# A change to a kernel

A Trainium2 kernel in Tile. Each change is traced through the code before it is run; then its result is given, and at the end why.

## The reference

~~~python
import jax, jax.numpy as jnp
from jax import lax
import numpy as np
D_MODEL = 1024
BATCH = 1
SEQ = 1024
DEPTH = 1
GRID_W = 64
CTX_LEN = 256
D_MIX = D_MODEL
D_ATTN = D_MIX // 2
D_CONV = D_MIX - D_ATTN
HEAD_DIM = 64
N_HEADS = D_ATTN // HEAD_DIM
WIN_H = 8
WIN_W = 16
CONV_K = 3
ROPE_THETA = 10000.0
RMS_EPS = 1e-6
SPLIT_POINTS = (D_ATTN, 2 * D_ATTN, 3 * D_ATTN, 4 * D_ATTN,
                4 * D_ATTN + D_CONV, 4 * D_ATTN + 2 * D_CONV, 4 * D_ATTN + 3 * D_CONV)
D_IN = 4 * D_ATTN + 4 * D_CONV
kernel_name = "hybrid_natten_shortconv_dit_block"
def rmsnorm(x, g):
    xf = x.astype(jnp.float32)
    y = xf * lax.rsqrt(jnp.mean(xf * xf, axis=-1, keepdims=True) + RMS_EPS)
    return (y * g.astype(jnp.float32)).astype(x.dtype)
def adaln(cond, w_ada, b_ada):
    m = jax.nn.silu(cond) @ w_ada + b_ada
    return jnp.split(m, 3, axis=-1)
def heads(t):
    return t.reshape(*t.shape[:-1], N_HEADS, HEAD_DIM)
def axial_rope(t, n_cols):
    S = t.shape[1]
    nf = HEAD_DIM // 4
    inv = ROPE_THETA ** (-jnp.arange(nf, dtype=jnp.float32) / nf)
    pos = jnp.arange(S, dtype=jnp.int32)
    row = (pos // n_cols).astype(jnp.float32)
    col = (pos % n_cols).astype(jnp.float32)
    ang = jnp.stack([row[:, None] * inv, col[:, None] * inv], axis=1)
    cos = jnp.cos(ang)[:, None, :, None, :]
    sin = jnp.sin(ang)[:, None, :, None, :]
    tf = t.astype(jnp.float32).reshape(*t.shape[:-1], 2, 2, nf)
    rot = jnp.stack([-tf[..., 1, :], tf[..., 0, :]], axis=-2)
    return (tf * cos + rot * sin).reshape(t.shape).astype(t.dtype)
def neighbourhood_attention(q, k, v, kc, vc, rpb):
    Bn, S, H, Dh = q.shape
    rows = S // GRID_W
    wh = min(WIN_H, rows)
    scale = Dh ** -0.5
    q_plain = q.reshape(Bn, rows, GRID_W, H, Dh)
    q_rot = axial_rope(q, GRID_W).reshape(Bn, rows, GRID_W, H, Dh)
    k_rot = axial_rope(k, GRID_W).reshape(Bn, rows, GRID_W, H, Dh)
    v_g = v.reshape(Bn, rows, GRID_W, H, Dh)
    qi = jnp.arange(rows)
    row_start = jnp.clip(qi - wh // 2, 0, rows - wh)
    row_idx = row_start[:, None] + jnp.arange(wh)[None, :]
    k_rows = k_rot[:, row_idx]
    v_rows = v_g[:, row_idx]
    cols = jnp.arange(GRID_W)
    col_start = jnp.clip(cols - WIN_W // 2, 0, GRID_W - WIN_W)
    col_valid = (cols[None, :] >= col_start[:, None]) & (cols[None, :] < col_start[:, None] + WIN_W)
    dr = row_idx - qi[:, None] + (WIN_H - 1)
    dc = jnp.clip(cols[None, :] - cols[:, None] + (WIN_W - 1), 0, 2 * WIN_W - 2)
    bias = rpb[:, dr[:, None, :, None], dc[None, :, None, :]].astype(jnp.float32)
    s_lat = jnp.einsum('biqhd,birkhd->bhiqrk', q_rot, k_rows,
                       preferred_element_type=jnp.float32) * scale + bias
    s_lat = jnp.where(col_valid[:, None, :], s_lat, -jnp.inf)
    s_ctx = jnp.einsum('biqhd,blhd->bhiql', q_plain, kc,
                       preferred_element_type=jnp.float32) * scale
    n_lat = wh * GRID_W
    s = jnp.concatenate([s_lat.reshape(*s_lat.shape[:4], n_lat), s_ctx], axis=-1)
    p = jax.nn.softmax(s, axis=-1).astype(v.dtype)
    p_lat = p[..., :n_lat].reshape(s_lat.shape)
    p_ctx = p[..., n_lat:]
    o = (jnp.einsum('bhiqrk,birkhd->biqhd', p_lat, v_rows)
         + jnp.einsum('bhiql,blhd->biqhd', p_ctx, vc))
    return o.reshape(Bn, S, H * Dh)
def context_attention(qc, kc, vc):
    Bn, L, H, Dh = qc.shape
    s = jnp.einsum('blhd,bmhd->bhlm', qc, kc, preferred_element_type=jnp.float32) * (Dh ** -0.5)
    p = jax.nn.softmax(s, axis=-1).astype(vc.dtype)
    return jnp.einsum('bhlm,bmhd->blhd', p, vc).reshape(Bn, L, H * Dh)
def centred_short_conv(u, w, b):
    L = u.shape[1]
    pad = CONV_K // 2
    up = jnp.pad(u, ((0, 0), (pad, pad), (0, 0)))
    y = b
    for i in range(CONV_K):
        y = y + up[:, i:i + L] * w[i]
    return y
def gated_short_conv(u, bg, cg, zc, conv_w, conv_b):
    return bg * centred_short_conv(cg * u, conv_w, conv_b) * jax.nn.silu(zc)
def hybrid_layer(x, ctx, c, c_ctx, w_ada, b_ada, norm_g, w_in, q_norm_g, k_norm_g,
                 rpb, conv_w, conv_b, w_out, update_ctx):
    shift, scale, gate = adaln(c, w_ada, b_ada)
    shift_c, scale_c, gate_c = adaln(c_ctx, w_ada, b_ada)
    h = rmsnorm(x, norm_g) * (1 + scale[:, None]) + shift[:, None]
    hc = rmsnorm(ctx, norm_g) * (1 + scale_c) + shift_c
    q, k, v, za, u, bg, cg, zc = jnp.split(h @ w_in, SPLIT_POINTS, axis=-1)
    q = rmsnorm(heads(q), q_norm_g)
    k = rmsnorm(heads(k), k_norm_g)
    if update_ctx:
        qc, kc, vc, zac, uc, bgc, cgc, zcc = jnp.split(hc @ w_in, SPLIT_POINTS, axis=-1)
    else:
        kc, vc = jnp.split(hc @ w_in[:, D_ATTN:3 * D_ATTN], 2, axis=-1)
    kc = rmsnorm(heads(kc), k_norm_g)
    vc = heads(vc)
    attn = neighbourhood_attention(q, k, heads(v), kc, vc, rpb) * jax.nn.silu(za)
    conv = gated_short_conv(u, bg, cg, zc, conv_w, conv_b)
    x_new = x + gate[:, None] * (jnp.concatenate([attn, conv], axis=-1) @ w_out)
    if update_ctx:
        qc = rmsnorm(heads(qc), q_norm_g)
        attn_c = context_attention(qc, kc, vc) * jax.nn.silu(zac)
        conv_c = gated_short_conv(uc, bgc, cgc, zcc, conv_w, conv_b)
        ctx_new = ctx + gate_c * (jnp.concatenate([attn_c, conv_c], axis=-1) @ w_out)
    else:
        ctx_new = ctx
    return x_new, ctx_new
def setup_inputs(seed: int = 0) -> dict:
    key = jax.random.key(seed)
    ks = jax.random.split(key, 14)
    f32 = jnp.float32
    x = jax.random.normal(ks[0], (BATCH, SEQ, D_MODEL), f32)
    c = jax.random.normal(ks[1], (BATCH, D_MODEL), f32)
    ctx = jax.random.normal(ks[2], (BATCH, CTX_LEN, D_MODEL), f32)
    c_ctx = jax.random.normal(ks[3], (D_MODEL,), f32)
    w_ada = jax.random.normal(ks[4], (DEPTH, D_MODEL, 3 * D_MODEL), f32) * (0.5 * D_MODEL ** -0.5)
    b_ada = jax.random.normal(ks[5], (DEPTH, 3 * D_MODEL), f32) * 0.01
    norm_g = 1.0 + 0.1 * jax.random.normal(ks[6], (DEPTH, D_MODEL), f32)
    w_in = jax.random.normal(ks[7], (DEPTH, D_MODEL, D_IN), f32) * D_MODEL ** -0.5
    q_norm_g = 1.0 + 0.1 * jax.random.normal(ks[8], (DEPTH, HEAD_DIM), f32)
    k_norm_g = 1.0 + 0.1 * jax.random.normal(ks[9], (DEPTH, HEAD_DIM), f32)
    rpb = 0.1 * jax.random.normal(ks[10], (DEPTH, N_HEADS, 2 * WIN_H - 1, 2 * WIN_W - 1), f32)
    conv_w = jax.random.normal(ks[11], (DEPTH, CONV_K, D_CONV), f32) * CONV_K ** -0.5
    conv_b = 0.01 * jax.random.normal(ks[12], (DEPTH, D_CONV), f32)
    w_out = jax.random.normal(ks[13], (DEPTH, D_MIX, D_MODEL), f32) * D_MIX ** -0.5
    return {"x": x, "c": c, "ctx": ctx, "c_ctx": c_ctx, "w_ada": w_ada, "b_ada": b_ada,
            "norm_g": norm_g, "w_in": w_in, "q_norm_g": q_norm_g, "k_norm_g": k_norm_g,
            "rpb": rpb, "conv_w": conv_w, "conv_b": conv_b, "w_out": w_out}
def reference(x, c, ctx, c_ctx, w_ada, b_ada, norm_g, w_in, q_norm_g, k_norm_g,
              rpb, conv_w, conv_b, w_out):
    for l in range(DEPTH):
        x, ctx = hybrid_layer(x, ctx, c, c_ctx, w_ada[l], b_ada[l], norm_g[l], w_in[l],
                              q_norm_g[l], k_norm_g[l], rpb[l], conv_w[l], conv_b[l], w_out[l],
                              update_ctx=(l < DEPTH - 1))
    return x
_drawn_inputs = setup_inputs
def setup_inputs(seed=0):
    import zlib
    import numpy as np
    out = dict(_drawn_inputs(seed))
    spreads = {}
    factors = {'ctx': 6.223,
     'b_ada': 7.052,
     'q_norm_g': 8.0,
     'k_norm_g': 8.0,
     'rpb': 50.423,
     'conv_b': 36.693}
    for name, (base, spread) in spreads.items():
        noise = np.random.default_rng([zlib.crc32(name.encode()), seed]).standard_normal(out[name].shape)
        drawn = base * np.exp(spread * noise) if base else spread * noise
        out[name] = __import__('jax').numpy.asarray(drawn.astype(out[name].dtype))
    for name, factor in factors.items():
        out[name] = (out[name] * factor).astype(out[name].dtype)
    return out
~~~

## The kernel

This version passes the check below. Parts that the changes do not touch are left out, as marked.

~~~python
from contextlib import ExitStack
import numpy as np
import concourse.bacc as bacc
import concourse.bass as bass
import concourse.tile as tile
from concourse import bass_isa, mybir
from concourse.bass_utils import run_bass_kernel_spmd
F32 = mybir.dt.float32
F32R = mybir.dt.float32r
BF16 = mybir.dt.bfloat16
AF = mybir.ActivationFunctionType
ALU = mybir.AluOpType
# ... lines 13 to 15 left out
P = 128
D = 1024
T = 1024
L = 256
KT = D // P
GW, GH = 64, 16
NB = 8
NH, HD = 8, 64
# ... lines 24 to 27 left out
def body(tc, es, x, c, ctxt, c_ctx, w_ada, b_ada, norm_g, w_in, q_g, k_g, rpbr, conv_w, conv_b,
         w_out, cst, out):
    nc = tc.nc
    pe, act, dve, pool, sp = nc.tensor, nc.scalar, nc.vector, nc.gpsimd, nc.sync
    def sbuf(name, side=None, bufs=1):
        kw = {} if side is None else {"side": side}
# ... lines 34 to 36 left out
    def mm3(ps, ah, al, bh, bl, first, last):
        pe.matmul(ps, ah, bh, start=first, stop=False)
        pe.matmul(ps, ah, bl, start=False, stop=False)
        pe.matmul(ps, al, bh, start=False, stop=last)
    dr = es.enter_context(tc.tile_pool(name="dr", bufs=1, space=DRAM))
    hc_d = dr.tile([KT, P, 2 * L], F32, name="hc_d")
    t2_d = dr.tile([8, NH * 31, 24], F32, name="t2_d")
    t3_d = dr.tile([NH, 16, 8, 384], F32, name="t3_d")
    o_d = dr.tile([NPAIR, P, T], F32, name="o_d")
    t_d = dr.tile([4, P, T], F32, name="t_d")
    z_d = dr.tile([KT, P, T], F32, name="z_d")
    g_d = dr.tile([1, D], F32, name="g_d")
    rs_d = dr.tile([NH, 2, 512], F32, name="rs_d")
    ri_d = dr.tile([NH, 2, 512], F32, name="ri_d")
    cp = es.enter_context(sbuf("cp"))
    cs = cp.tile([P, cst.shape[1] - P - 2], F32, name="cs")
    ci = cp.tile([P, P + 2], F32, name="ci")
    sp.dma_start(ci, cst[:, 0:P + 2])
    ident, comb = ci[:, 0:P], ci[0:4, P:P + 2]
    o = 0
    cos_t = cs[:, o:o + 512].rearrange("p (b d) -> p b d", b=NB); o += 512
    sin_t = cs[:, o:o + 512].rearrange("p (b d) -> p b d", b=NB); o += 512
# ... lines 59 to 61 left out
    rows = [(c[0], 8), (c_ctx, 8), (norm_g[0], 8), (b_ada[0, 0:2048], 16),
            (conv_w[0], 12), (conv_b[0], 4)]
    r = 0
    for src, n in rows:
        if len(src.shape) == 2:
            sp.dma_start(vec[r:r + n], src.rearrange("t (a p) -> (t a) p", p=P))
        else:
            sp.dma_start(vec[r:r + n], src.rearrange("(a p) -> a p", p=P))
# ... lines 70 to 82 left out
    hs = ExitStack()
    hpool = hs.enter_context(sbuf("hpool", side="right"))
    hh = [hpool.tile([P, T], F32R, name=f"hh{k}") for k in range(KT)]
    hl = [hpool.tile([P, T], F32R, name=f"hl{k}") for k in range(KT)]
    class Pair:
        pass
    def load_chunk(pp, col, k, bufs=8):
        raw = pp.tile([P, 3, P], F32, name="wr", tag="wr", bufs=2)
        sp.dma_start(raw, bass.AP(w_in.tensor, w_in.offset + (k * P) * 4096 + col,
                                  [[4096, P], [512, 3], [1, P]]))
        raw = raw[:].rearrange("p a b -> p (a b)")
        wh = pp.tile([P, 384], F32R, name="wh", tag="wh", bufs=bufs)
        wl = pp.tile([P, 384], F32R, name="wl", tag="wl", bufs=bufs)
        act.copy(wh, raw)
        dve.tensor_tensor(wl, raw, wh[:].bitcast(F32), ALU.subtract)
        return wh, wl
    def head_rms(pp, ps, qn, n):
        sq = pp.tile([P, 256], F32, name="sq", tag="sq", bufs=2)
        act.activation(sq[:, :n * HD], ps[:, :n * HD], AF.Square)
        ss = pp.tile([P, 4], F32, name="ss", tag="ss", bufs=3)
        dve.tensor_reduce(ss[:, :n], sq[:, :n * HD].rearrange("p (h d) -> p h d", d=HD), AX.X, ALU.add)
        pool.tensor_scalar(ss[:, :n], ss[:, :n], 1.0 / HD, EPS, ALU.mult, ALU.add)
        pool.tensor_tensor(ss[:, :n], ss[:, :n], mhalf[:, :n], ALU.pow)
        for h in range(n):
            dve.scalar_tensor_tensor(qn[:, h * HD:(h + 1) * HD], ps[:, h * HD:(h + 1) * HD],
                                     ss[:, h:h + 1], gqk[:, 1 if n == 2 else h // 2],
                                     ALU.mult, ALU.mult)
    def put_v(vh, vl, ps):
        src = ps.rearrange("p (s d) -> p s d", s=2)
        v2 = vh.rearrange("p (a d) -> p a d", d=HD)[:, 0:3:2]
        l2 = vl.rearrange("p (a d) -> p a d", d=HD)[:, 0:3:2]
        act.copy(v2, src)
        dve.tensor_tensor(l2, src, v2.bitcast(F32), ALU.subtract)
    def put_k(kt, kl, ps, at, n):
        a, b = slice(0, 64), slice(64, P)
        cols = slice(at, at + n)
        act.copy(kt[a, 0, cols], ps[a])
        act.copy(kt[b, 1, cols], ps[b])
        dve.tensor_tensor(kl[a, cols], ps[a], kt[a, 0, cols].bitcast(F32), ALU.subtract)
        dve.tensor_tensor(kl[b, cols], ps[b], kt[b, 1, cols].bitcast(F32), ALU.subtract)
# ... lines 123 to 132 stand in the diff
        dve.tensor_tensor(rot[:].rearrange("p (h d) -> p h d", h=4),
                          qn[:].rearrange("p (h d) -> p h d", h=4),
                          cos_t[:, t:t + 1].broadcast_to([P, 4, HD]), ALU.mult)
        for f in range(2):
            sn = sin_t[:, t].rearrange("p (o a f i) -> p o a f i", o=1, a=2, f=2)[:, :, :, f]
            pool.tensor_tensor(t4[:, :, :, f], q4[:, :, :, 1 - f],
                               sn.broadcast_to([P, 4, 2, 16]), ALU.mult)
        dve.tensor_tensor(rot, rot, tmp, ALU.add)
        return qn, rot
    def put_qk(psT, tag, pr, two, t0):
        pA = psT.tile([P, 2, 2, P], F32, name="trA", tag=tag, bufs=2)
        pB = psT.tile([P, 512], F32, name="trB", tag=tag, bufs=2)
        for i, (qn, rot) in enumerate(two):
            pe.transpose(pA[:, 0, i], rot[:, 0:P], ident)
            pe.transpose(pA[:, 1, i], qn[:, 0:P], ident)
            pe.transpose(pB[:, i * P:(i + 1) * P], rot[:, P:256], ident)
        a, b = slice(0, 64), slice(64, P)
        cols = slice(t0 * P, (t0 + 2) * P)
        src = pA[:].rearrange("p k i d -> p k (i d)")
        act.copy(pr.q[a, :, 0, cols], src[a])
        act.copy(pr.q[b, :, 1, cols], src[b])
        dve.tensor_tensor(pr.q[b, :, 0, cols], src[a], pr.q[a, :, 0, cols].bitcast(F32), ALU.subtract)
        dve.tensor_tensor(pr.q[a, :, 1, cols], src[b], pr.q[b, :, 1, cols].bitcast(F32), ALU.subtract)
        put_k(pr.k, pr.kl, pB[:, :256], t0 * P, 256)
    def ctx_part(pp, psT, pr, ch):
        acc = [psT.tile([P, 512], F32, name="cacc", tag="S", bufs=2) for _ in range(2)]
        for k in range(KT):
            hcs = pp.tile([P, 2, L], F32R, name="hcs", tag="hcs", bufs=3)
            sp.dma_start(hcs[:].bitcast(F32), hc_d[k].rearrange("p (a t) -> p a t", a=2))
            wh, wl = ch[k]
            for i in range(2):
                mm3(acc[i][:, :256], hcs[:, 0, i * P:(i + 1) * P], hcs[:, 1, i * P:(i + 1) * P],
# ... lines 165 to 171 stand in the diff
        put_k(pr.kc, pr.klc, pB[:, :256], 0, 256)
    def proj_tile(psT, ch, t, ks=range(KT), ps=None):
        if ps is None:
            ps = psT.tile([P, 512], F32, name="pacc", tag="SO"[t % 2], bufs=2)
        for k in ks:
            wh, wl = ch[k]
            mm3(ps[:, :384], hh[k][:, t * P:(t + 1) * P], hl[k][:, t * P:(t + 1) * P],
                wh, wl, k == 0, k == KT - 1)
        return ps
    def unit(col):
        raw = uw.tile([P, KT, P], F32, name="uraw", tag="uraw", bufs=1)
        sp.dma_start(raw, w_in[0, :, col:col + P].rearrange("(k p) n -> p k n", p=P))
        wh = uw.tile([P, KT, P], F32R, name="uh", tag="uh", bufs=2)
        wl = uw.tile([P, KT, P], F32R, name="ul", tag="ul", bufs=2)
        act.copy(wh, raw)
        dve.tensor_tensor(wl, raw, wh[:].bitcast(F32), ALU.subtract)
        for half in range(2):
            ps = psm.tile([P, 512], F32, name="pu", tag="U", bufs=2)
            cols = slice(half * 512, (half + 1) * 512)
            for k in range(KT):
                mm3(ps, wh[:, k], wl[:, k], hh[k][:, cols], hl[k][:, cols], k == 0, k == KT - 1)
            yield half, ps
    def blocked(v):
        return v.rearrange("p (b r c) -> p b r c", b=4, r=16)
    def natural(v, half):
        return v.rearrange("p (r b c) -> p b r c", r=16, b=8)[:, 4 * half:4 * half + 4]
    def z_col(f):
        return CZA + f * P if f < 4 else CZC + (f - 4) * P
    def spill_z(f):
        for half, ps in unit(z_col(f)):
            zb = cvp.tile([P, 512], F32, name="zb", tag="ub", bufs=2)
            act.copy(zb, ps)
            sp.dma_start(z_d[f, :, half * 512:(half + 1) * 512], zb)
    def conv_group(i, done=None):
        def halves_of(col):
            return enumerate(done[col]) if done else unit(col + i * P)
        cu = cvp.tile([P, T + 2], F32, name="cu", tag="cu", bufs=1)
        pool.memset(cu[:, 0:1], 0.0)
        pool.memset(cu[:, T + 1:T + 2], 0.0)
        ub = {}
        for half, ps in halves_of(CU):
            ub[half] = cvp.tile([P, 512], F32, name="ub", tag="ub", bufs=2)
            act.copy(ub[half], ps)
        for half, ps in halves_of(CCG):
            dve.tensor_tensor(natural(cu[:, 1:T + 1], half), blocked(ps), blocked(ub[half][:]), ALU.mult)
        cv = cvp.tile([P, T], F32, name="cv", tag="cv", bufs=1)
        pool.tensor_scalar(cv, cu[:, 1:T + 1], cw[:, 4 + i:5 + i], cb[:, i:i + 1], ALU.mult, ALU.add)
        dve.scalar_tensor_tensor(cv, cu[:, 0:T], cw[:, i:i + 1], cv, ALU.mult, ALU.add)
        dve.scalar_tensor_tensor(cv, cu[:, 2:T + 2], cw[:, 8 + i:9 + i], cv, ALU.mult, ALU.add)
        for half, ps in halves_of(CBG):
            tb = cvp.tile([P, 512], F32, name="tb", tag="ub", bufs=2)
            dve.tensor_tensor(blocked(tb[:]), blocked(ps), natural(cv[:], half), ALU.mult)
            sp.dma_start(t_d[i, :, half * 512:(half + 1) * 512], tb)
    uw = es.enter_context(sbuf("uw"))
    cvs = ExitStack()
    cvp = cvs.enter_context(sbuf("cvp"))
    xs = ExitStack()
# ... lines 229 to 231 left out
    xp = xs.enter_context(sbuf("xp", side="right"))
    pst = ExitStack()
    ps0 = pst.enter_context(psum("ps0"))
    pv = ps0.tile([P, 512], F32, name="pv", tag="tr", bufs=8)
    pe.transpose(pv[:, :nvec], vec[:nvec], ident[:nvec, :nvec])
    dve.tensor_copy(vecT, pv[:, :nvec])
    act.activation(c2[:].rearrange("p a k -> p (a k)"), vecT[:, 0:16], AF.Silu)
    dve.tensor_scalar(b1, bsc, 1.0, None, ALU.add)
    c4 = cp.tile([P, KT, 4], F32R, name="c4")
    c4h = c4[:, :, 0:2].rearrange("p k a -> p a k")
    act.copy(c4h, c2)
    dve.tensor_tensor(c4[:, :, 2:4].rearrange("p k a -> p a k"), c2, c4h.bitcast(F32), ALU.subtract)
    def load_slab(k):
        parts = []
        for j in range(2):
            s = sl.tile([P, KT, P], F32, name="slab", tag="slab", bufs=3)
            sp.dma_start(s, bass.AP(w_ada.tensor, w_ada.offset + j * 1024 + k * P,
                                    [[3072, P], [3072 * P, KT], [1, P]]))
            parts.append(s)
        return parts
    def slab_mm(k, parts):
        sh = sl.tile([P, KT, 2, P], F32R, name="slabh", tag="slabh", bufs=1)
        so = sl.tile([P, KT, 2, P], F32R, name="slabl", tag="slabl", bufs=1)
        pr_ = ps0.tile([P, 512], F32, name="pr", tag="tr", bufs=8)
        for j in range(2):
            act.copy(sh[:, :, j], parts[j])
            dve.tensor_tensor(so[:, :, j], parts[j], sh[:, :, j].bitcast(F32), ALU.subtract)
# ... lines 259 to 263 left out
        act.copy(rw, pr_[:4, :256])
        pm = ps0.tile([P, 512], F32, name="pm", tag="tr", bufs=8)
        for j in range(2):
            pe.matmul(pm[:, 2 * j:2 * j + 2], rw[:, j * P:(j + 1) * P], comb,
                      start=(j == 0), stop=(j == 1), skip_group_check=True)
        abk = ab[:, k].rearrange("p (w j) -> p j w", w=2)
        dve.tensor_scalar(abk[:, 0], pm[:, 0:2], bsh[:, k:k + 1], None, ALU.add)
        dve.tensor_scalar(abk[:, 1], pm[:, 2:4], b1[:, k:k + 1], ng[:, k:k + 1], ALU.add, ALU.mult)
    def rms(xtile, n_name):
        sqj = xp.tile([P, D], BF16, name="sqj", tag="sqj", bufs=1)
        ss = xp.tile([P, 1], F32, name="xss", tag="xss", bufs=4)
        act.activation(sqj, xtile, AF.Square, accum_out=ss)
        pool.tensor_scalar(ss, ss, 1.0 / D, EPS, ALU.mult, ALU.add)
        pool.tensor_tensor(ss, ss, mhalf[:, 0:1], ALU.pow)
        dve.tensor_scalar(xtile, xtile, ss, None, ALU.mult)
    slabs = {0: load_slab(0)}
    xT = [xt.tile([P, T], F32, name=f"xT{k}") for k in range(KT)]
    slab_mm(0, slabs[0])
    for g in range(4):
        two = []
        for i in range(2):
            t = 2 * g + i
            xx = xp.tile([P, D], F32, name="xx", tag="xx", bufs=4)
            sp.dma_start(xx, x[0, t * P:(t + 1) * P])
            rms(xx, t)
            two.append(xx)
        for k2 in range(KT // 2):
            pt = ps0.tile([P, 2, 256], F32, name="pt", tag="tr", bufs=8)
            for kk in range(2):
                for i in range(2):
                    k = 2 * k2 + kk
                    pe.transpose(pt[:, kk, i * P:(i + 1) * P], two[i][:, k * P:(k + 1) * P], ident)
            for kk in range(2):
                k = 2 * k2 + kk
                src = pt[:, kk].rearrange("p (r b c) -> p r b c", r=4, b=8)
                dst = xT[k][:].rearrange("p (b r c) -> p r b c", b=8, r=16)[:, 4 * g:4 * g + 4]
                if kk == 0:
                    act.copy(dst, src)
                else:
                    dve.tensor_copy(dst, src)
    sp.dma_start(cs, cst[:, P + 2:])
    gqk = cp.tile([P, 2, HD], F32, name="gqk")
    sp.dma_start(gqk[:, 0], q_g.broadcast_to([P, HD]))
    sp.dma_start(gqk[:, 1], k_g.broadcast_to([P, HD]))
    dve.tensor_scalar(gqk[:, 0], gqk[:, 0], 0.125, None, ALU.mult)
    acc0 = [[ps0.tile([P, 512], F32, name=f"acc{u}{i}", tag="tr", bufs=8) for i in range(2)] for u in range(3)]
    xcs = []
    for k in range(KT):
        if k + 1 < KT:
            slabs[k + 1] = load_slab(k + 1)
        wh, wl = load_chunk(pp0, CU, k, 3)
        dve.tensor_scalar(xT[k], xT[k], ab[:, k, 1:2], ab[:, k, 0:1], ALU.mult, ALU.add)
        act.copy(hh[k], xT[k])
        dve.tensor_tensor(hl[k], xT[k], hh[k][:].bitcast(F32), ALU.subtract)
        if k + 1 < KT:
            slab_mm(k + 1, slabs[k + 1])
        for u in range(3):
            for half in range(2):
                uc, cols = slice(u * P, (u + 1) * P), slice(half * 512, (half + 1) * 512)
                mm3(acc0[u][half], wh[:, uc], wl[:, uc], hh[k][:, cols], hl[k][:, cols], k == 0, k == KT - 1)
    for i in range(2):
        xx = xp.tile([P, D], F32, name="xx", tag="xx", bufs=4)
        sp.dma_start(xx, ctxt[0, i * P:(i + 1) * P])
        rms(xx, 8 + i)
        xcs.append(xx)
    for k2 in range(KT // 2):
        pt = ps0.tile([P, 2, 256], F32, name="pt", tag="tr", bufs=8)
        for kk in range(2):
            k = 2 * k2 + kk
            for i in range(2):
                pe.transpose(pt[:, kk, i * P:(i + 1) * P], xcs[i][:, k * P:(k + 1) * P], ident)
# ... lines 335 to 341 stand in the diff
            hcl = xp.tile([P, L], F32R, name="hcl", tag="hcl", bufs=2)
            dve.tensor_tensor(hcl, hcw, hch[:].bitcast(F32), ALU.subtract)
            sp.dma_start(hc_d[k, :, 0:L], hch[:].bitcast(F32))
            sp.dma_start(hc_d[k, :, L:2 * L], hcl[:].bitcast(F32))
    conv_group(0, {u: acc0[n] for n, u in enumerate((CU, CBG, CCG))})
    xs.close()
    pst.close()
    psm = es.enter_context(psum("psm"))
    prs = ExitStack()
    prp = prs.enter_context(sbuf("prp", side="right"))
    pr = Pair()
    pr.q = prp.tile([P, 2, 2, T], F32R, name="q_s")
    pr.k = prp.tile([P, 2, T], F32R, name="k_s")
    pr.kl = prp.tile([P, T], F32R, name="k_l")
    pr.vh = prp.tile([P, NB, 192], F32R, name="v_h")
    pr.vl = prp.tile([P, NB, 192], F32R, name="v_l")
    pr.kc = prp.tile([P, 2, L], F32R, name="kc_s")
    pr.klc = prp.tile([P, L], F32R, name="kc_l")
    pr.vch = prp.tile([P, 2, 192], F32R, name="vc_h")
    pr.vcl = prp.tile([P, 2, 192], F32R, name="vc_l")
    for v, val in ((pr.vh, 1.0), (pr.vl, 0.0), (pr.vch, 1.0), (pr.vcl, 0.0)):
        pool.memset(v[:, :, 64:128].bitcast(F32), val)
    for kc in range(8):
        sp.dma_start(t2_d[kc], bass.AP(rpbr.tensor, rpbr.offset + 7 - kc, [[31, NH * 31], [1, 24]]))
    t2 = t2_d[:]
    for kr in range(16):
# ... lines 368 to 502 stand in the diff
    def gate_part():
        gacc = cvp.tile([P, D], F32, name="gacc", tag="cv", bufs=1)
        pool.memset(gacc, 0.0)
        sp.dma_start(gacc[0:1], b_ada[0:1, 2 * D:3 * D])
        for q in range(8):
            gs = uw.tile([P, KT, P], F32, name="gs", tag="uraw", bufs=1)
            sp.dma_start(gs, bass.AP(w_ada.tensor, w_ada.offset + 2 * D + q * P,
                                     [[3072, P], [3072 * P, KT], [1, P]]))
            ga = gacc[:, q * P:(q + 1) * P]
            for kt in range(KT):
                dve.scalar_tensor_tensor(ga, gs[:, kt], c2[:, 0, kt:kt + 1], ga, ALU.mult, ALU.add)
        for nh in range(2):
            ps = psm.tile([P, 512], F32, name="pgate", tag="U", bufs=2)
            pe.matmul(ps, ones, gacc[:, nh * 512:(nh + 1) * 512], start=True, stop=True)
            gr = cvp.tile([P, 512], F32, name="gr", tag="ub", bufs=2)
            act.copy(gr[0:1], ps[0:1])
            sp.dma_start(g_d[:, nh * 512:(nh + 1) * 512], gr[0:1])
    direct = (1, 2, 3)
    for i in range(4):
        if i:
            conv_group(i)
        spill_z(4 + i)
    gate_part()
    spill_z(0)
    cvs.close()
    op = es.enter_context(sbuf("op"))
    yh = [op.tile([P, T], F32R, name=f"yh{f}") for f in range(KT)]
    yl = [op.tile([P, T], F32R, name=f"yl{f}") for f in range(KT)]
    def load_wo(wp, nh, f):
        raw = op.tile([P, 512], F32, name="woraw", tag="woraw", bufs=2)
        sp.dma_start(raw, w_out[0, f * P:(f + 1) * P, nh * 512:(nh + 1) * 512])
        wh = wp.tile([P, 512], F32R, name=f"woh{f}")
        wl = wp.tile([P, 512], F32R, name=f"wol{f}")
        act.copy(wh, raw)
        dve.tensor_tensor(wl, raw, wh[:].bitcast(F32), ALU.subtract)
        return wh, wl
    gate = op.tile([P, D], F32, name="gate")
    sp.dma_start(gate, g_d.broadcast_to([P, D]))
    forder = [4, 5, 6, 7, 0, 1, 2, 3]
    def gated(f, half, z):
        cols = slice(half * 512, (half + 1) * 512)
        zs = op.tile([P, 512], F32, name="zs", tag="zs", bufs=2)
        tb = op.tile([P, 512], F32, name="zt", tag="zt", bufs=2)
        sp.dma_start(tb, (o_d[f] if f < 4 else t_d[f - 4])[:, cols])
        if z is None:
            sp.dma_start(zs, z_d[f, :, cols])
            z = zs
        act.activation(zs, z, AF.Silu)
        dve.tensor_tensor(tb, tb, zs, ALU.mult)
        act.copy(natural(yh[f][:], half), blocked(tb[:]))
        dve.tensor_tensor(natural(yl[f][:], half), blocked(tb[:]),
                          natural(yh[f][:].bitcast(F32), half), ALU.subtract)
# ... lines 555 to 561 left out
    wp0 = es.enter_context(sbuf("wp0"))
    wo = [{f: load_wo(wp0, 0, f) for f in forder}]
    hs.close()
    wp1 = es.enter_context(sbuf("wp1", side="right"))
    wo.append({f: load_wo(wp1, 1, f) for f in forder})
    for nh in range(2):
        cols = slice(nh * 512, (nh + 1) * 512)
        for t in range(NB):
            rows = slice(t * P, (t + 1) * P)
            ps = psm.tile([P, 512], F32, name="pout", tag="U", bufs=2)
            for f in forder:
                mm3(ps, yh[f][:, rows], yl[f][:, rows], *wo[nh][f], f == forder[0], f == forder[-1])
            xr = op.tile([P, 512], F32, name="xr", tag="zt", bufs=2)
            sp.dma_start(xr, x[0, rows, cols])
            ot = op.tile([P, 512], F32, name="ot", tag="zs", bufs=2)
            dve.tensor_tensor(ot, ps, gate[:, cols], ALU.mult)
            pool.tensor_tensor(ot, ot, xr, ALU.add)
            sp.dma_start(out[0, rows, cols], ot)
def constants():
    p = np.arange(P)
    nf = HD // 4
    inv = np.power(10000.0, -np.arange(nf, dtype=np.float64) / nf).astype(np.float32)
    row = (p // 8).astype(np.float32)[:, None, None] + np.zeros((1, NB, 1), np.float32)
    col = (p % 8).astype(np.float32)[:, None, None] + 8.0 * np.arange(NB, dtype=np.float32)[None, :, None]
    ang = np.stack([row * inv, col * inv], axis=2).astype(np.float32)
    cos, sin = (f(ang.astype(np.float64)).astype(np.float32) for f in (np.cos, np.sin))
    cos = np.stack([cos, cos], axis=3)
    sin = np.stack([-sin, sin], axis=3)
    kr, kc = (p // 8)[:, None, None], (p % 8)[:, None, None]
    qr, q = np.arange(16)[None, :, None], (np.arange(24) - 8)[None, None, :]
    start = np.clip(qr - 4, 0, GH - 8)
    rowok = (kr >= start) & (kr < start + 8)
    colok = (kc - q >= -8) & (kc - q < 8)
    m_int = np.where(rowok & colok, np.float32(0), np.float32(NEG))
    m_row = np.where(rowok, np.float32(0), np.float32(NEG))[:, :, 0]
    comb = np.eye(2)[p % 2]
    parts = [np.eye(P), comb, cos, sin, m_int, m_row]
    return np.concatenate([a.reshape(P, -1).astype(np.float32) for a in parts], axis=1)
_INS = ["x", "c", "ctx", "c_ctx", "w_ada", "b_ada", "norm_g", "w_in", "q_norm_g", "k_norm_g", "rpb",
        "conv_w", "conv_b", "w_out"]
def kernel(**inputs):
    nc = bacc.Bacc("TRN2", target_bir_lowering=False, num_devices=1)
    arrays = {n: np.ascontiguousarray(inputs[n]) for n in _INS}
    rpb = arrays["rpb"][0]
    padded = np.zeros((NH, 31, 31), rpb.dtype)
    padded[:, 8:23] = rpb[:, ::-1, ::-1]
    arrays["rpb"] = padded
    arrays["cst"] = constants()
# ... lines 610 to 616 stand in the diff
~~~

## The check

Each version is built for the chip and then run in the instruction-level simulator with its race detector on. The run must end, and the outputs must be finite and agree with the reference within bounds. A version can fail by a data race, a semaphore race, a deadlock, NaN or inf, wrong values, a read of memory that it has not written, or a refusal by the build. The simulator fills memory that was never written with NaN and refuses most reads of bytes that still belong to an earlier tile. Tile gives a tile its slot at its first write; tiles of one tag take their slots in the order in which the code first writes them, while other ready work may be reordered; a deadlock over slots is found when the kernel is built.

## Change 1, to the kernel above

~~~diff
--- before.py
+++ after.py
@@ -123,10 +123,10 @@
         act.copy(kt[b, 0, cols], ps[a])
         act.copy(kt[a, 1, cols], ps[b])
     def evict_tile(pp, pr, ps, t):
-        qn = pp.tile([P, 256], F32, name="qn", tag="qn", bufs=3)
+        qn = pp.tile([P, 256], F32, name="qn", tag="qn", bufs=5)
         head_rms(pp, ps, qn, 4)
         put_v(pr.vh[:, t], pr.vl[:, t], ps[:, 256:384])
-        rot = pp.tile([P, 256], F32, name="rot", tag="rot", bufs=3)
+        rot = pp.tile([P, 256], F32, name="rot", tag="rot", bufs=5)
         tmp = pp.tile([P, 256], F32, name="rtmp", tag="rtmp", bufs=2)
         q4 = qn[:].rearrange("p (h a f i) -> p h a f i", h=4, a=2, f=2)
         t4 = tmp[:].rearrange("p (h a f i) -> p h a f i", h=4, a=2, f=2)
@@ -165,7 +165,7 @@
                     wh[:, P:384], wl[:, P:384], k == 0, k == KT - 1)
         pB = psT.tile([P, 512], F32, name="trC", tag="C", bufs=2)
         for i in range(2):
-            qn = pp.tile([P, 256], F32, name="qn", tag="qn", bufs=3)
+            qn = pp.tile([P, 256], F32, name="qn", tag="qn", bufs=5)
             head_rms(pp, acc[i], qn, 2)
             put_v(pr.vch[:, i], pr.vcl[:, i], acc[i][:, P:256])
             pe.transpose(pB[:, i * P:(i + 1) * P], qn[:, 0:P], ident)
@@ -335,7 +335,6 @@
         for kk in range(2):
             k = 2 * k2 + kk
             hcw = xp.tile([P, L], F32, name="hcw", tag="hcw", bufs=2)
-            hcs = xp.tile([P, 2, L], F32, name="hco", tag="hco", bufs=2)
             hch = xp.tile([P, L], F32R, name="hch", tag="hch", bufs=2)
             act.activation(hcw, pt[:, kk], AF.Identity, bias=ab[:, k, 2:3], scale=ab[:, k, 3:4])
             act.copy(hch, hcw)
@@ -368,135 +367,169 @@
         sp.dma_start(t3_d[:, kr], bass.AP(t2.tensor, t2.offset + (15 - kr) * 24,
                                           [[744, NH], [NH * 744, 8], [1, 384]]))
     def attention(ap, p):
-        for s in range(2):
-            h = 2 * p + s
-            rows = slice(64 * s, 64 * s + 64)
-            vcol = slice(64 * s, 64 * s + P)
+        mx = ap.tile([P, T], F32, name="mx")
+        mg = ap.tile([P, T], F32, name="mg")
+        late = {}
+        steps = [(hd, g) for hd in (head(ap, p, s, mx, mg, late) for s in range(2)) for g in range(4)]
+        for n in range(len(steps) + 1):
+            if n < len(steps):
+                hd, g = steps[n]
+                hd.scores_of(g)
+            if n:
+                hd, g = steps[n - 1]
+                hd.out_of(g, n)
+            for f in late.pop(n, []):
+                f(n)
+        for n in range(len(steps) + 1, len(steps) + 5):
+            for f in late.pop(n, []):
+                f(n)
+    class head:
+        def __init__(self, ap, p, s, mx, mg, late):
+            self.ap, self.p, self.s, self.mx, self.mg, self.late = ap, p, s, mx, mg, late
+            self.h = 2 * p + s
+            self.begun = False
+        def begin(self):
+            ap, h = self.ap, self.h
+            self.begun = True
+            self.rows = slice(64 * self.s, 64 * self.s + 64)
+            self.vcol = slice(64 * self.s, 64 * self.s + P)
             bm = ap.tile([P, 16, 24], F32, name="bm", tag="bm", bufs=2)
-            be = ap.tile([P, 2, 16, 8], F32, name="be", tag="be", bufs=2)
+            be = ap.tile([P, 2, 16, 8], F32, name="be", tag="be", bufs=1)
             bf = bm[:].rearrange("p a b -> p (a b)")
             sp.dma_start(bf, t3_d[h].rearrange("a b c -> (a b) c"))
             mr = m_row.rearrange("p (a o) -> p a o", o=1).broadcast_to([P, 16, 8])
             pool.tensor_tensor(be[:, 0], bm[:, :, 0:8], mr, ALU.add)
             pool.tensor_tensor(be[:, 1], bm[:, :, 16:24], mr, ALU.add)
             pool.tensor_tensor(bf, bf, m_int, ALU.add)
-            bmv = bm[:].rearrange("p r (o c) -> p o r c", o=3)
-            mx = ap.tile([P, T], F32, name="mx", tag="mx", bufs=2)
-            mg = ap.tile([P, T], F32, name="mg", tag="mg", bufs=1)
-            po = [psm.tile([P, 512], F32, name="po", tag="O", bufs=2) for _ in range(2)]
-            begun = [False, False]
-            sbt, cps = {}, {}
-            def ctx_scores(g):
-                pc = psm.tile([P, 2, 256], F32, name="pc", tag="C", bufs=2)
-                q = pr.q[:, 1, s, g * 256:(g + 1) * 256]
-                for i in range(2):
-                    pe.matmul(pc[:, i], pr.kc[:, s, i * P:(i + 1) * P], q,
-                              start=(i == 0), stop=False, skip_group_check=True)
-                    pe.matmul(pc[:, i], pr.klc[rows, i * P:(i + 1) * P], q[rows],
-                              start=False, stop=(i == 1), skip_group_check=True)
-                sc = ap.tile([P, 2, 256], F32, name="sc", tag="sc", bufs=3)
-                act.copy(sc, pc)
-                dve.tensor_tensor(mx[:, g * 256:(g + 1) * 256], pc[:, 0], sc[:, 1], ALU.max)
-                cps[g] = sc
-            def scores(j):
-                lo, hi = max(j - 1, 0), min(j + 1, NB - 1)
-                n = (hi - lo + 1) * P
-                ps = psm.tile([P, 512], F32, name="pss", tag="S", bufs=2)
-                q = pr.q[:, 0, s, lo * P:(hi + 1) * P]
-                pe.matmul(ps[:, :n], pr.k[:, s, j * P:(j + 1) * P], q, start=True, stop=False)
-                pe.matmul(ps[:, :n], pr.kl[rows, j * P:(j + 1) * P], q[rows], start=False, stop=True)
-                sb = ap.tile([P, 384], F32, name="sb", tag="sb", bufs=5)
-                pv = ps[:, :n].rearrange("p (o r c) -> p o r c", r=16, c=8)
-                sv = sb[:, :n].rearrange("p (o r c) -> p o r c", r=16, c=8)
-                o0 = lo - j + 1
-                parts = [(0, hi - lo + 1, bmv[:, o0:o0 + hi - lo + 1])]
-                if j == 1:
-                    parts = [(0, 1, be[:, 0:1]), (1, 3, bmv[:, 1:3])]
-                if j == NB - 2:
-                    parts = [(0, 2, bmv[:, 0:2]), (2, 3, be[:, 1:2])]
-                for a, b, bias in parts:
-                    dve.tensor_tensor(sv[:, a:b], pv[:, a:b], bias, ALU.add)
-                m = mx[:, lo * P:(hi + 1) * P]
-                dve.tensor_tensor(m, m, sb[:, :n], ALU.max)
-                sbt[j] = (sb, lo, hi, n)
-            def halves(shape, tag, bufs):
-                ph = ap.tile(shape, F32R, name="ph" + tag, tag="ph" + tag, bufs=bufs)
-                pl = ap.tile(shape, F32R, name="pl" + tag, tag="pl" + tag, bufs=bufs)
-                return ph, pl
-            def pv(bank, cols, vh, vl, ph, pl, last):
-                o_ = po[bank][:, cols]
-                pe.matmul(o_, vh, ph, start=not begun[bank], stop=False, skip_group_check=True)
-                pe.matmul(o_, vh, pl, start=False, stop=False, skip_group_check=True)
-                pe.matmul(o_, vl, ph, start=False, stop=last, skip_group_check=True)
-                begun[bank] = True
-            def lat_out(j):
-                sb, lo, hi, n = sbt.pop(j)
-                w = sb[:, :n]
-                dve.tensor_tensor(w, w, mg[:, lo * P:(hi + 1) * P], ALU.subtract)
-                act.activation(w, w, AF.Exp)
-                ph, pl = halves([P, 384], "l", 4)
-                act.copy(ph[:, :n], w)
-                dve.tensor_tensor(pl[:, :n], w, ph[:, :n].bitcast(F32), ALU.subtract)
-                for a, b in ((lo, min(hi, 3)), (max(lo, 4), hi)):
-                    if a <= b:
-                        src = slice((a - lo) * P, (b + 1 - lo) * P)
-                        pv(a // 4, slice((a % 4) * P, (b % 4 + 1) * P), pr.vh[:, j, vcol],
-                           pr.vl[:, j, vcol], ph[:, src], pl[:, src], (a // 4, j) in ((0, 4), (1, 7)))
-            def ctx_out(g):
-                sc = cps.pop(g)
-                m = mg[:, g * 256:(g + 1) * 256].rearrange("p (o q) -> p o q", o=1)
-                dve.tensor_tensor(sc, sc, m.broadcast_to([P, 2, 256]), ALU.subtract)
-                act.activation(sc, sc, AF.Exp)
-                ph, pl = halves([P, 2, 256], "c", 2)
-                act.copy(ph, sc)
-                pool.tensor_tensor(pl, sc, ph[:].bitcast(F32), ALU.subtract)
-                for i in range(2):
-                    pv(g // 2, slice((g % 2) * 256, (g % 2 + 1) * 256), pr.vch[:, i, vcol],
-                       pr.vcl[:, i, vcol], ph[:, i], pl[:, i], False)
-            def finish(bank):
-                cols = slice(bank * 512, (bank + 1) * 512)
-                r0 = 64 - 64 * s
-                ob = ap.tile([P, 512], F32, name="ob", tag="ob", bufs=2)
-                rb = ap.tile([P, 512], F32, name="rb", tag="rb", bufs=1)
-                act.copy(ob, po[bank])
-                sp.dma_start(rs_d[h, bank:bank + 1], ob[r0:r0 + 1])
-                ri = ap.tile([P, 4], F32, name="ri", tag="ri", bufs=2)
-                sp.dma_start(ri, rs_d[h, bank].rearrange("(p c) -> p c", c=4))
+            self.be, self.bmv = be, bm[:].rearrange("p r (o c) -> p o r c", o=3)
+            self.po = [psm.tile([P, 512], F32, name="po", tag="O", bufs=2) for _ in range(2)]
+            self.bank = [False, False]
+            self.sbt, self.cps = {}, {}
+        def scores_of(self, g):
+            if not self.begun:
+                self.begin()
+            for j in ((0, 1, 2), (3, 4), (5, 6), (7,))[g]:
+                if j == 0:
+                    self.ctx_scores(0)
+                if j % 2 and j + 1 < NB:
+                    self.ctx_scores((j + 1) // 2)
+                self.scores(j)
+            cols = slice(g * 256, (g + 1) * 256)
+            pool.partition_all_reduce(self.mg[:, cols], self.mx[:, cols], P, bass_isa.ReduceOp.max)
+        def out_of(self, g, n):
+            for j in ((0,), (1, 2), (3, 4), (5, 6, 7))[g]:
+                self.lat_sub(j)
+            self.ctx_out(g)
+            for j in ((0,), (1, 2), (3, 4), (5, 6, 7))[g]:
+                self.lat_out(j)
+            if g == 2:
+                self.finish(0, n)
+            if g == 3:
+                self.finish(1, n)
+        def ctx_scores(self, g):
+            ap, s, rows, mx = self.ap, self.s, self.rows, self.mx
+            pc = psm.tile([P, 2, 256], F32, name="pc", tag="C", bufs=2)
+            q = pr.q[:, 1, s, g * 256:(g + 1) * 256]
+            for i in range(2):
+                pe.matmul(pc[:, i], pr.kc[:, s, i * P:(i + 1) * P], q,
+                          start=(i == 0), stop=False, skip_group_check=True)
+                pe.matmul(pc[:, i], pr.klc[rows, i * P:(i + 1) * P], q[rows],
+                          start=False, stop=(i == 1), skip_group_check=True)
+            sc = ap.tile([P, 2, 256], F32, name="sc", tag="sc", bufs=4)
+            act.copy(sc, pc)
+            dve.tensor_tensor(mx[:, g * 256:(g + 1) * 256], pc[:, 0], sc[:, 1], ALU.max)
+            self.cps[g] = sc
+        def scores(self, j):
+            ap, s, rows, mx, be, bmv = self.ap, self.s, self.rows, self.mx, self.be, self.bmv
+            lo, hi = max(j - 1, 0), min(j + 1, NB - 1)
+            n = (hi - lo + 1) * P
+            ps = psm.tile([P, 512], F32, name="pss", tag="S", bufs=2)
+            q = pr.q[:, 0, s, lo * P:(hi + 1) * P]
+            pe.matmul(ps[:, :n], pr.k[:, s, j * P:(j + 1) * P], q, start=True, stop=False)
+            pe.matmul(ps[:, :n], pr.kl[rows, j * P:(j + 1) * P], q[rows], start=False, stop=True)
+            sb = ap.tile([P, 384], F32, name="sb", tag="sb", bufs=8)
+            pv = ps[:, :n].rearrange("p (o r c) -> p o r c", r=16, c=8)
+            sv = sb[:, :n].rearrange("p (o r c) -> p o r c", r=16, c=8)
+            o0 = lo - j + 1
+            parts = [(0, hi - lo + 1, bmv[:, o0:o0 + hi - lo + 1])]
+            if j == 1:
+                parts = [(0, 1, be[:, 0:1]), (1, 3, bmv[:, 1:3])]
+            if j == NB - 2:
+                parts = [(0, 2, bmv[:, 0:2]), (2, 3, be[:, 1:2])]
+            for a, b, bias in parts:
+                dve.tensor_tensor(sv[:, a:b], pv[:, a:b], bias, ALU.add)
+            m = mx[:, lo * P:(hi + 1) * P]
+            dve.tensor_tensor(m, m, sb[:, :n], ALU.max)
+            self.sbt[j] = (sb, lo, hi, n)
+        def pv(self, bank, cols, vh, vl, ph, pl, last):
+            o_ = self.po[bank][:, cols]
+            pe.matmul(o_, vh, ph, start=not self.bank[bank], stop=False, skip_group_check=True)
+            pe.matmul(o_, vh, pl, start=False, stop=False, skip_group_check=True)
+            pe.matmul(o_, vl, ph, start=False, stop=last, skip_group_check=True)
+            self.bank[bank] = True
+        def lat_sub(self, j):
+            sb, lo, hi, n = self.sbt[j]
+            w = sb[:, :n]
+            dve.tensor_tensor(w, w, self.mg[:, lo * P:(hi + 1) * P], ALU.subtract)
+            act.activation(w, w, AF.Exp)
+        def lat_out(self, j):
+            ap, vcol = self.ap, self.vcol
+            sb, lo, hi, n = self.sbt.pop(j)
+            w = sb[:, :n]
+            ph = ap.tile([P, 384], F32R, name="phl", tag="phl", bufs=4)
+            pl = ap.tile([P, 384], F32R, name="pll", tag="pll", bufs=3)
+            act.copy(ph[:, :n], w)
+            dve.tensor_tensor(pl[:, :n], w, ph[:, :n].bitcast(F32), ALU.subtract)
+            for a, b in ((lo, min(hi, 3)), (max(lo, 4), hi)):
+                if a <= b:
+                    src = slice((a - lo) * P, (b + 1 - lo) * P)
+                    self.pv(a // 4, slice((a % 4) * P, (b % 4 + 1) * P), pr.vh[:, j, vcol],
+                            pr.vl[:, j, vcol], ph[:, src], pl[:, src], (a // 4, j) in ((0, 4), (1, 7)))
+        def ctx_out(self, g):
+            ap, vcol = self.ap, self.vcol
+            sc = self.cps.pop(g)
+            m = self.mg[:, g * 256:(g + 1) * 256].rearrange("p (o q) -> p o q", o=1)
+            dve.tensor_tensor(sc, sc, m.broadcast_to([P, 2, 256]), ALU.subtract)
+            act.activation(sc, sc, AF.Exp)
+            ph = ap.tile([P, 2, 256], F32R, name="phc", tag="phc", bufs=2)
+            pl = ap.tile([P, 2, 256], F32R, name="plc", tag="plc", bufs=2)
+            act.copy(ph, sc)
+            pool.tensor_tensor(pl, sc, ph[:].bitcast(F32), ALU.subtract)
+            for i in range(2):
+                self.pv(g // 2, slice((g % 2) * 256, (g % 2 + 1) * 256), pr.vch[:, i, vcol],
+                        pr.vcl[:, i, vcol], ph[:, i], pl[:, i], False)
+        def finish(self, bank, n):
+            ap, h, rows, p = self.ap, self.h, self.rows, self.p
+            cols = slice(bank * 512, (bank + 1) * 512)
+            r0 = 64 - 64 * self.s
+            ob = ap.tile([P, 512], F32, name="ob", tag="ob", bufs=2)
+            rb = ap.tile([P, 512], F32, name="rb", tag="rb", bufs=1)
+            act.copy(ob, self.po[bank])
+            sp.dma_start(rs_d[h, bank:bank + 1], ob[r0:r0 + 1])
+            ri = ap.tile([P, 4], F32, name="ri", tag="ri", bufs=2)
+            sp.dma_start(ri, rs_d[h, bank].rearrange("(p c) -> p c", c=4))
+            def norm(n):
                 dve.reciprocal(ri, ri)
                 sp.dma_start(ri_d[h, bank].rearrange("(p c) -> p c", c=4), ri)
                 sp.dma_start(rb[rows], ri_d[h, bank:bank + 1].broadcast_to([64, 512]))
-                dve.tensor_tensor(ob[rows], ob[rows], rb[rows], ALU.mult)
+                self.late.setdefault(n + 2, []).append(scale)
+            def scale(n):
+                pool.tensor_tensor(ob[rows], ob[rows], rb[rows], ALU.mult)
                 sp.dma_start(o_d[p, rows, cols], ob[rows])
-            ctx_scores(0)
-            for j in range(NB):
-                if j % 2 and j + 1 < NB:
-                    ctx_scores((j + 1) // 2)
-                scores(j)
-                g = {2: 0, 4: 1, 6: 2, 7: 3}.get(j)
-                if g is None:
-                    continue
-                cols = slice(g * 256, (g + 1) * 256)
-                pool.partition_all_reduce(mg[:, cols], mx[:, cols], P, bass_isa.ReduceOp.max)
-                for jj in {0: (0,), 1: (1, 2), 2: (3, 4), 3: (5, 6, 7)}[g]:
-                    if jj == 5:
-                        ctx_out(3)
-                    lat_out(jj)
-                if g < 3:
-                    ctx_out(g)
-                if g == 2:
-                    finish(0)
-                if g == 3:
-                    finish(1)
+            self.late.setdefault(n + 1, []).append(norm)
     for p in range(NPAIR):
         with sbuf("ppn") as pp:
             ch = [load_chunk(pp, CQ + p * P, k) for k in range(KT)]
-            two = []
-            for t in range(NB):
-                two.append(evict_tile(pp, pr, proj_tile(psm, ch, t), t))
-                if t % 2:
-                    put_qk(psm, "C", pr, two, t - 1)
-                    two = []
             ctx_part(pp, psm, pr, ch)
+            ev = {}
+            for t in range(NB + 1):
+                if t < NB:
+                    ps = proj_tile(psm, ch, t)
+                if t % 2 == 1 and t >= 3 or t == NB:
+                    t0 = t - 3 if t < NB else t - 2
+                    put_qk(psm, "C", pr, [ev.pop(t0), ev.pop(t0 + 1)], t0)
+                if t < NB:
+                    ev[t] = evict_tile(pp, pr, ps, t)
         with sbuf("att") as ap:
             attention(ap, p)
     prs.close()
@@ -610,7 +643,7 @@
     aps = [nc.dram_tensor(f"in_{n}", a.shape, mybir.dt.from_np(a.dtype), kind="ExternalInput").ap()
            for n, a in arrays.items()]
     out = nc.dram_tensor("out", (1, T, D), F32, kind="ExternalOutput").ap()
-    with tile.TileContext(nc) as tc, ExitStack() as es:
+    with tile.TileContext(nc, schedule_with_timeline_sim=True) as tc, ExitStack() as es:
         body(tc, es, *aps, out)
     r = run_bass_kernel_spmd(nc, [{f"in_{n}": a for n, a in arrays.items()}], core_ids=[0])
     return r.results[0]["out"]
~~~

### Trace

1. Hunks in order, no judgement.
 - `evict_tile`: tags `qn` and `rot` go from 3 to 5 slots of 1024 B.
 - `ctx_part`: `qn` goes to 5 slots.
 - ctx norm: the `hcs`/`hco` tile is dropped.
 - `attention`: closures become class `head`. `mx` and `mg` become one buffer each, shared by both heads. `be` goes 2→1, `sb` 5→8, `sc` 3→4, `pll` 4→3. Output work trails scores by one step, and normalisation is deferred through `late`.
 - Pair loop: `ctx_part` comes first, and `put_qk` is delayed.
 - `TileContext` gets `schedule_with_timeline_sim=True`.

2. The dropped `hco` tile: the printed lines of that loop store `hch` and `hcl` to `hc_d` and never use `hcs`. Nothing read it.

3. Pair loop by hand. t=0,1,2: project, evict, no `put_qk`. t=3: project, `put_qk` with `ev.pop(0), ev.pop(1)`, t0=0, then evict 3. t=5: t0=2. t=7: t0=4. t=8=NB: t0=6, pops 6 and 7. All four column pairs are written. Live `qn` peaks at 3 before the evict, within 5. PSUM: `pacc` alternates tags S and O, two banks each, and evict t reads its `ps` before the next tile of that tag is needed twice over. `put_qk` takes both C banks and returns them.

4. `ctx_part` first: does it read anything produced later? It reads `ch[k]`, `hc_d` and `gqk`, all written earlier. The eight `wh`/`wl` chunks have 8 slots and are read again by `proj_tile`, so none is replaced. Its outputs `pr.kc`, `pr.vch` are read only in `attention`.

5. Names in the class. `head` is bound in `body` before `attention(ap, p)` is called. The inner generator makes one object per s, and four g share it. `begin` sets `rows`, `vcol`, `be`, `bmv`, `po`, `bank`, `sbt`, `cps` before any use. The local `pv` in `scores` does not hide `self.pv`, which is an attribute. `norm` looks up `scale` when it is called, after `finish` defined it.

6. Is `mx` complete when reduced? g=0 reduces blocks 0,1 after j=0,1,2. g=1 reduces blocks 2,3 after j≤4. g=2 reduces 4,5 after j≤6. g=3 reduces 6,7 after j=7. `ctx_scores` initialises 0:256 at j=0, 256:512 at j=1, 512:768 at j=3, 768:1024 at j=5. j=1 touches block 2 after its initialisation in the same trip; j=3 touches block 4 likewise; j=5 block 6 likewise.

7. Does head 1 damage a shared `mg` still needed by head 0? At n=4 head 1's g=0 reduce writes `mg[:, 0:256]`, then `hd.out_of(3, 4)` of head 0 reads it. That call covers j=5,6,7, lowest lo=4, so columns 512:1024, and `ctx_out(3)` reads 768:1024. Disjoint. Head 0's j=3 (lo=2) was read at n=3. At n=5 head 1 writes 256:512, after everything of head 0. Within a head, out g=1 reads up to 512 and g=2 up to block 5, that is 768, all reduced already. The `mx` overwrite at n=4 follows head 0's four reduces in code order, and Tile tracks that write-after-read.

8. PSUM accumulation. Bank 0: first matmul is `ctx_out(0)`, start True, columns 0:256. `lat_out(0)` adds there. `ctx_out(1)` at g=1 writes 256:512 on clear bits before j=1,2. Last is j=4, block 3, with `last` True for (0,4), then `finish(0, n)` in the same call. Bank 1: is anything written before its start? j=2 has hi=3, so none. `ctx_out(2)` starts it ahead of `lat_out(3)` block 4. `ctx_out(3)` finds 768:1024 partly written by nothing: j=4 has hi=5. j=7 ends it. The start clears bits over the whole bank and later matmuls overwrite where clear, as the Trainium skill's PSUM page says. Only one start per bank occurs.

9. Slots. `sb` live: 3, 5→4, 6→4, 5→3, then head 1 gives 6→3; 8 exist. `sc`: 2, 3→2, 3→2, 2→1, then 3; 4 exist. `be` single: head 0 last reads it at j=6, n=2; head 1 writes it at n=4. `bm` has one slot per head. `po` head 1 is first written at n=5, after `finish(0)` at n=3 and `finish(1)` at n=4 released head 0's banks. `pll` 3: each is consumed within its `lat_out`.

10. Timing of `late`. Head 0: finish(0) n=3 → norm n=4 → scale n=6; finish(1) n=4 → norm n=5 → scale n=7. Head 1: finish n=7, norm 8, scale 10; finish n=8, norm 9, scale 11. The tail loop runs n=9..12, so nothing stays unrun.

11. `ob`, 2 slots: written at n=3, 4, 7, 8. The third needs scale of n=6, the fourth that of n=7, which runs in `late` before n=8. `ri`, 2 slots: each is released at its norm, one step after its load.

12. `rb`, 1 slot. The first write is the DMA in `norm`. rb0 is written at n=4 and read at n=6, yet rb1 is written at n=5. Does rb1 wait on something behind itself? Its DMA waits for the release of rb0, that is for `pool.tensor_tensor(ob[rows], ob[rows], rb[rows], ALU.mult)` at n=6. That instruction needs ob0 and rb0's load only. In code order between them, Pool has head 1's g=1 and g=2 reduces and `plc` subtractions. These need scores, PSUM tags S, C, O and `mg`, none of which uses a SP transfer after rb1's: the next on SP is the `o_d` store, after the scale. So even with each queue kept in code order the graph has no cycle; other ready work passes the blocked DMA. rb3 (n=9) against rb2 (scale n=10) has the same form, with no SP transfer between. It would fail only if slot allocation stopped all engines, contrary to ready work being reordered.

13. Values of the deferred scale: `rb` is loaded for `rows` only and read for `rows` only; `ob` stays whole. Pool's operands are all SBUF, legal. `rs_d` write then read, and `ri_d` likewise, go through tracked tiles.

14. Space for "att", bytes: mx+mg 8192, bm 3072, be 1024, sb 12288, sc 8192, phl 6144, pll 4608, phc+plc 8192, ob 4096, rb 2048, ri the same as before: 57856 plus ri. Before: bm 3072, be 2048, mx 8192, mg 4096, sb 7680, sc 6144, phl+pll 12288, phc+plc 8192, ob 4096, rb 2048: 57856 plus ri. Equal. "ppn" from printed tags: 3072+24576+2048+5120+5120+2048+6144 = 48128 plus small `ss`, under "att" in the same place.

15. The scheduling flag alters issue choice; dependencies still hold the orders above. Its internals are not printed, so no fault is derived from it.

16. Weighing: no certain fault was found. The riskiest new access is rb1's load at n=5 into the single `rb` slot, closed because the n=6 Pool multiply depends on nothing behind that load. Next is shared `mg`, closed by lo=4 for j=5. The forecast is a pass, with remaining doubt on slot scheduling.

Verdict before the run: it passes the check (chance of passing: 79 in 100).

### Result

The version passed the check.

## Why change 1 passed

A near version produced NaN or inf:

~~~text
NonfiniteError: o_d_60 has 65536 nan elements, 100%
~~~

From that version to this one (the hunks that bear on the fault; 4 others are left out):

~~~diff
--- before.py
+++ after.py
@@ -371,5 +370,5 @@
         mx = ap.tile([P, T], F32, name="mx")
         mg = ap.tile([P, T], F32, name="mg")
-        late = []
+        late = {}
         steps = [(hd, g) for hd in (head(ap, p, s, mx, mg, late) for s in range(2)) for g in range(4)]
         for n in range(len(steps) + 1):
@@ -379,13 +378,10 @@
             if n:
                 hd, g = steps[n - 1]
-                hd.out_of(g)
-            for f in [f for at, f in late if at <= n]:
-                f()
-            late[:] = [(at, f) for at, f in late if at > n]
-            for k, (at, f) in enumerate(late):
-                if at < 0:
-                    late[k] = (n + 2, f)
-        for at, f in late:
-            f()
+                hd.out_of(g, n)
+            for f in late.pop(n, []):
+                f(n)
+        for n in range(len(steps) + 1, len(steps) + 5):
+            for f in late.pop(n, []):
+                f(n)
     class head:
         def __init__(self, ap, p, s, mx, mg, late):
@@ -421,5 +417,5 @@
             cols = slice(g * 256, (g + 1) * 256)
             pool.partition_all_reduce(self.mg[:, cols], self.mx[:, cols], P, bass_isa.ReduceOp.max)
-        def out_of(self, g):
+        def out_of(self, g, n):
             for j in ((0,), (1, 2), (3, 4), (5, 6, 7))[g]:
                 self.lat_sub(j)
@@ -428,7 +424,7 @@
                 self.lat_out(j)
             if g == 2:
-                self.finish(0)
+                self.finish(0, n)
             if g == 3:
-                self.finish(1)
+                self.finish(1, n)
         def ctx_scores(self, g):
             ap, s, rows, mx = self.ap, self.s, self.rows, self.mx
@@ -503,5 +499,5 @@
                 self.pv(g // 2, slice((g % 2) * 256, (g % 2 + 1) * 256), pr.vch[:, i, vcol],
                         pr.vcl[:, i, vcol], ph[:, i], pl[:, i], False)
-        def finish(self, bank):
+        def finish(self, bank, n):
             ap, h, rows, p = self.ap, self.h, self.rows, self.p
             cols = slice(bank * 512, (bank + 1) * 512)
@@ -513,13 +509,13 @@
             ri = ap.tile([P, 4], F32, name="ri", tag="ri", bufs=2)
             sp.dma_start(ri, rs_d[h, bank].rearrange("(p c) -> p c", c=4))
-            def norm():
+            def norm(n):
                 dve.reciprocal(ri, ri)
                 sp.dma_start(ri_d[h, bank].rearrange("(p c) -> p c", c=4), ri)
                 sp.dma_start(rb[rows], ri_d[h, bank:bank + 1].broadcast_to([64, 512]))
-                self.late.append((-1, scale))
-            def scale():
+                self.late.setdefault(n + 2, []).append(scale)
+            def scale(n):
                 pool.tensor_tensor(ob[rows], ob[rows], rb[rows], ALU.mult)
                 sp.dma_start(o_d[p, rows, cols], ob[rows])
-            self.late.append((-1, norm))
+            self.late.setdefault(n + 1, []).append(norm)
     for p in range(NPAIR):
         with sbuf("ppn") as pp:
~~~

The easiest place to break is the deferred call chain: `finish` queues `norm`, `norm` queues `scale`, and only `scale` writes `o_d[p, rows, cols]`. `late` is now a dict keyed by step. `late.pop(n, [])` removes a step's list before its functions run, and `norm` adds `scale` under `n + 2`, a key not yet popped. The finishes at n=3, 4, 7 and 8 give `norm` at 4, 5, 8 and 9, and `scale` at 6, 7, 10 and 11. The tail loop covers 9 to 12, so all four stores are emitted.

The near version queued `(-1, norm)`. The filter `at <= n` ran it in the same step, and it appended `(-1, scale)` to `late`. Next came `late[:] = [(at, f) for at, f in late if at > n]`, which dropped that entry, since -1 is not above n. The line that would have re-stamped entries with `n + 2` came too late, and the final loop found an empty list. No `scale` was ever traced, so `o_d` was never written. The 65536 elements at 100% fit one read of `o_d[f][:, cols]`, 128 x 512, in `gated`; that this is the reporting read is likely. The rule, from the stated check, is that unwritten memory holds NaN. The loss itself is plain Python list order in the code.

On a chip. No chip run of this version is shown, and a pass in the simulator leaves that open.

The trace in hindsight. The forecast was right. Step 10 decided it: it ran the `late` keys by hand to "nothing stays unrun", which is the property that the near version lacks. The recount agrees with its steps 3, 4, 5, 6, 9, 10, 11 and 12. Step 16 ranked the single `rb` slot and the shared `mg` as riskiest, although the neighbouring failure lay in the queue of step 10. Step 12 rested partly on how the builder orders slot waits: the load of the second `rb` is written at n=5, before the multiply at n=6 that frees the first. The pass settles that this builds and runs without deadlock. Step 15 left the scheduling flag's internals open; the pass shows no fault there. Step 2 rested on the printed lines of the loop, which do suffice.

To carry over. When stores are deferred through a Python queue whose callbacks queue further callbacks, run the queue by hand and check that entries added during the drain survive the clean-up and are reached before the last step. Count the final stores against the regions read later.
